# A change to a kernel

A Trainium2 kernel in Tile. Each change is traced through the code before it is run; then its result is given, and at the end why.

## The inputs

From the reference program:

~~~python
D_MODEL = 1024
BATCH = 1
SEQ = 2048
DEPTH = 1
D_MIX = D_MODEL
D_GLA = D_MIX // 2
D_MLA = D_MIX - D_GLA
GLA_HEADS = 4
GLA_DV = D_GLA // GLA_HEADS
GLA_DK = GLA_DV // 2
GLA_QK = GLA_HEADS * GLA_DK
GLA_GATE_RANK = 16
GLA_TAU = 16.0
GLA_CHUNK = 64
MLA_HEADS = 4
MLA_DV = D_MLA // MLA_HEADS
MLA_D_NOPE = 128
MLA_D_ROPE = 64
MLA_Q_RANK = 256
MLA_KV_RANK = 128
ROPE_THETA = 10000.0
Q_BLOCK = 128
RMS_EPS = 1e-6
LN_EPS = 1e-5
DEEPNORM_ALPHA = (2.0 * DEPTH) ** 0.25
DEEPNORM_BETA = (8.0 * DEPTH) ** -0.25
IN_SPLITS = (GLA_QK, GLA_QK, D_GLA, D_GLA, GLA_GATE_RANK, GLA_GATE_RANK,
             MLA_Q_RANK, MLA_KV_RANK, MLA_D_ROPE, D_MLA)
IN_COLS = sum(IN_SPLITS)
kernel_name = "hymba_gla_mla_deepnorm_encoder"
~~~

The reference program's inputs, by name, type and shape:

~~~text
x: float32 [1, 2048, 1024]
positions: int32 [1, 2048]
w_in: float32 [1, 1024, 2528]
gla_wg2_fwd: float32 [1, 16, 256]
gla_bg_fwd: float32 [1, 256]
gla_wg2_bwd: float32 [1, 16, 256]
gla_bg_bwd: float32 [1, 256]
gla_norm_g: float32 [1, 128]
mla_q_norm_g: float32 [1, 256]
mla_w_uq: float32 [1, 256, 768]
mla_kv_norm_g: float32 [1, 128]
mla_w_ukv: float32 [1, 128, 1024]
w_out: float32 [1, 1024, 1024]
ln_g: float32 [1, 1024]
ln_b: float32 [1, 1024]
~~~

## The kernel

This version passes the check below. Parts that the changes do not touch are left out, as marked.

~~~python
import math
from contextlib import ExitStack
import numpy as np
import concourse.bass as bass
import concourse.tile as tile
from concourse import mybir
F32 = mybir.dt.float32
F32R = mybir.dt.float32r
I32 = mybir.dt.int32
AF = mybir.ActivationFunctionType
ALU = mybir.AluOpType
AX = mybir.AxisListType
PSUM = bass.MemoryType.PSUM
DRAM = bass.MemoryType.DRAM
P = 128
S = 2048
D = 1024
NK = D // P
NCH = S // P
H = 4
NA = 1056
W_PIECES = ((2, 2, 2, 2), (2, 2, 2, 2), (2, 2, 2, 2))
A_GROUPS = ((0, 288), (288, 384), (672, 384))
QB = 512
NQB = S // QB
NKT = S // P
KW = P + 4
TAU_INV = 1.0 / 16.0
RMS_EPS = 1e-6
LN_EPS = 1e-5
ALPHA = 2.0 ** 0.25
QK_SCALE = 192.0 ** -0.5
EXP_LN = "natural_log_exp_and_others"
LATE_GATES = (NCH - 1, NCH - 2, 0)
STORE_POOL = (0, 1)
W_POOL = (3, 5)
RND = 1.5 * 2.0 ** 23
PV_MODE = "dpdpndpd"
PV_LAST = {14: "ddpdnddd", 15: "ddddnddd"}
def _trunc(v, bits):
    m, e = math.frexp(v)
    h = math.ldexp(math.floor(m * 2 ** bits), e - bits)
    return h, v - h
class K:
    def __init__(self, tc, ins, out):
        self.tc, self.nc, self.ins, self.out = tc, tc.nc, ins, out
    def hi(self, dst, src, eng="act"):
        nc = self.nc
        if eng == "act":
            return nc.scalar.activation(dst, src, AF.Copy).ins
        else:
            return nc.vector.tensor_copy(dst, src).ins
    def lo(self, dst, src, hi, eng="dve"):
        e = self.nc.vector if eng == "dve" else self.nc.gpsimd
        return e.tensor_tensor(dst, src, hi.bitcast(F32), ALU.subtract).ins
    def after(self, *ins):
        s = ExitStack()
        for i in ins:
            s.enter_context(self.tc.issue_after(i))
        return s
    def mm3(self, out, ah, al, bh, bl, start=True, stop=True):
        mm = self.nc.tensor.matmul
        mm(out, ah, bh, start=start, stop=False)
        mm(out, ah, bl, start=False, stop=False)
        return mm(out, al, bh, start=False, stop=stop).ins
    def rsqrt(self, pool, u, n, name):
        nc = self.nc
        l = pool.tile([P, n], F32, tag=f"rs_l{n}", name=f"{name}_l")
        y = pool.tile([P, n], F32, tag=f"rs_y{n}", name=f"{name}_y")
        t = pool.tile([P, n], F32, tag=f"rs_t{n}", name=f"{name}_t")
        r = pool.tile([P, n], F32, tag=f"rs_r{n}", name=f"{name}_r")
# ... lines 72 to 78 left out
    def load_w(self, pool, stage, src, ncols, tag, k, lo_eng="dve", hi_eng="act", bufs=None):
        wh = pool.tile([P, ncols], F32R, tag=f"{tag}h{k}", name=f"{tag}h{k}")
        wl = pool.tile([P, ncols], F32R, tag=f"{tag}l{k}", name=f"{tag}l{k}")
        st = stage.tile([P, ncols], F32, tag=f"st{ncols}", name=f"{tag}s{k}", bufs=bufs)
        self.nc.sync.dma_start(st, src)
        self.hi(wh, st, hi_eng)
        self.lo(wl, st, wh, lo_eng)
        return wh, wl
    def load_ws(self, pool, srcs, ncols, tag, on_pool=()):
        names = lambda p: [f"{tag}{p}{k}" for k in range(NK)]
        raw = [pool.tile([P, ncols], F32, tag=tag, name=n) for n in names("r")]
        for r, src in zip(raw, srcs):
            self.nc.sync.dma_start(r, src)
        yield
        wh = [pool.tile([P, ncols], F32R, tag=tag, name=n) for n in names("h")]
        W = []
        for k, n in enumerate(names("l")):
            wl = pool.tile([P, ncols], F32R, tag=tag, name=n)
            self.hi(wh[k], raw[k])
            self.lo(wl, raw[k], wh[k], "pool" if k in on_pool else "dve")
            W.append((wh[k], wl))
        yield W
    def load_x(self, c, name, n=1, parts=1):
        xs = []
        for j in range(n):
            xf = self.xfp.tile([P, NK, P], F32, tag="xf", name=f"{name}f{n * c + j}", bufs=2)
            for k in range(0, NK, NK // parts):
                ks = slice(k, k + NK // parts)
                self.nc.sync.dma_start(xf[:, ks], self.ins["xT"][n * c + j][:, ks])
            xs.append(xf)
        return xs
    def split_x(self, pool, xs, c, name, eng="pool", parts=1):
        n = len(xs)
        xh = pool.tile([P, NK, n, P], F32R, tag="xh", name=f"{name}h{c}", bufs=2)
        xl = pool.tile([P, NK, n, P], F32R, tag="xl", name=f"{name}l{c}", bufs=2)
        for j, xf in enumerate(xs):
            for k in range(0, NK, NK // parts):
                ks = slice(k, k + NK // parts)
                self.hi(xh[:, ks, j], xf[:, ks])
                self.lo(xl[:, ks, j], xf[:, ks], xh[:, ks, j], eng)
        return xh, xl
    def run(self):
        tc, nc, ins = self.tc, self.nc, self.ins
        with ExitStack() as top:
            cp = top.enter_context(tc.tile_pool(name="const", bufs=1))
            self.cp = cp
            dp = top.enter_context(tc.tile_pool(name="scr", bufs=1, space=DRAM))
            self.qd_s = [dp.tile([P, H * P], F32, name=f"qd_s{c}") for c in range(NCH)]
            self.oi_s = [dp.tile([P, H * P], F32, name=f"oi_s{c}") for c in range(NCH)]
            self.su_s = [dp.tile([P, H * P], F32, name=f"su_s{c}") for c in range(NCH)]
            self.u_s = [dp.tile([P, H * P], F32, name=f"u_s{c}") for c in range(NCH)]
            self.qa_s = [[dp.tile([P, H, QB], F32, name=f"q{p}_s{b}") for p in "hl"] for b in range(NQB)]
            self.qr_s = [[dp.tile([H, 64, QB], F32, name=f"r{p}_s{b}") for p in "hl"] for b in range(NQB)]
            self.gm_s = [dp.tile([P, H, QB], F32, name=f"gm_s{b}") for b in range(NQB)]
            self.oa_s = [dp.tile([P, H, P], F32, name=f"oa_s{c}") for c in range(NCH)]
            self.rope_s = [dp.tile([P, NCH, n, 32], F32, name=f"rope_s{n}") for n in (1, 2)]
            self.r_s = [dp.tile([1, QB], F32, name=f"r_s{i}") for i in range(NQB * H)]
            self.ob_s = [dp.tile([P, H, QB], F32, name=f"ob_s{b}") for b in range(NQB)]
            ident = cp.tile([P, P], F32, name="ident")
            self.ident = ident
            self.gkv_c = cp.tile([P, 1], F32, name="gkv_c")
            self.gn_c = cp.tile([P, 1], F32, name="gn_c")
            self.cw = cp.tile([P, NCH, 3, H], F32, name="cw")
            psum = ExitStack()
            pspool = lambda n: psum.enter_context(tc.tile_pool(name=n, bufs=2, space=PSUM, reuse_waits="tile"))
            self.gp, self.ip, self.tr = pspool("gp"), pspool("ip"), pspool("tr")
            self.xfp = top.enter_context(tc.tile_pool(name="xfp", bufs=2, reuse_waits="tile"))
            edge = top.enter_context(tc.tile_pool(name="edge", bufs=1, side="right"))
            edge.tile([P, 8], F32, name="edge")
            wgs = ExitStack()
            self.wgp = wgs.enter_context(tc.tile_pool(name="wgp", bufs=1, side="right"))
            self.xab = wgs.enter_context(tc.tile_pool(name="xab", bufs=2, side="right"))
# ... lines 151 to 153 left out
            self.wz = top.enter_context(tc.tile_pool(name="wz", bufs=2 * NK + 1, reuse_waits="tile"))
            bcs = ExitStack()
            self.wm = bcs.enter_context(tc.tile_pool(name="wm", bufs=2 * NK + 1, reuse_waits="tile"))
            self.bc = bcs.enter_context(tc.tile_pool(name="bc", bufs=1, reuse_waits="tile"))
            self.wl = bcs.enter_context(tc.tile_pool(name="wl", bufs=2, reuse_waits="tile"))
            self.late_gates()
            wgs.close()
            rp = top.enter_context(tc.tile_pool(name="res", bufs=1, side="right", reuse_waits="tile"))
            self.ckvT_h = rp.tile([P, NKT, KW], F32R, name="ckvT_h")
            self.ckvT_l = rp.tile([P, NKT, KW], F32R, name="ckvT_l")
            self.kr = rp.tile([P, NKT, KW], F32R, name="krs")
            self.vh = rp.tile([P, NKT, P], F32R, name="vh")
            self.vl = rp.tile([P, NKT, P], F32R, name="vl")
            self.vf = {k: rp.tile([P, P], F32, name=f"vf{k}") for k in range(NKT) if PV_MODE[k // 2] == "n"}
# ... lines 168 to 170 left out
            self.wof = top.enter_context(tc.tile_pool(name="wof", bufs=NK + 1, side="right", reuse_waits="tile"))
            self.attention()
    def setup_q(self, w1, ps):
        nc, ins, bc = self.nc, self.ins, self.bc
        for t, n in ((self.gkv_c, "gkv_col"), (self.gn_c, "gn_col")):
            nc.sync.dma_start(t, ins[n])
        gq = bc.tile([P, 2], F32, name="gq")
        nc.sync.dma_start(gq, ins["gq_col"])
        gkv_b = w1.tile([P, P], F32, tag="ckv", name="gkv_b")
        nc.sync.dma_start(gkv_b, ins["gkv_bc"])
        t1 = w1.tile([P, 2, 512], F32, tag="qa", name="wkr")
# ... lines 182 to 185 left out
        wqT = w1.tile([P, H, 256], F32, tag="gm", name="wqT")
        nc.sync.dma_start(wqT, ins["wqT"])
        nc.vector.tensor_scalar(gq, gq, QK_SCALE, None, ALU.mult)
        yield
        for ct in range(2):
            nc.scalar.activation(wqr[:, ct], wqr[:, ct], AF.Copy, scale=gq[:, ct:ct + 1])
        self.hi(self.wqr_h, wqr)
        self.lo(self.wqr_l, wqr, self.wqr_h, "pool")
        for ct in range(2):
            yield
            pa = ps.tile([P, 512], F32, tag="tr", name=f"pabs{ct}")
            for h in range(H):
                nc.tensor.matmul(pa[:, h * P:(h + 1) * P], wqT[:, h, ct * P:(ct + 1) * P], wkT[:, h], start=True,
                                 stop=True)
            wa = w1.tile([P, H, P], F32, tag="og", name=f"wabs{ct}", bufs=2)
# ... lines 201 to 204 left out
            self.lo(self.wabs_l[:, ct], wa, self.wabs_h[:, ct], "pool")
        yield
    def rope_angles(self, pos_i, pos_f, invf, hpi):
        V = self.nc.vector
        V.tensor_copy(pos_f, pos_i)
        A, n, r2 = self.sin[:, :, 1, :], self.sin[:, :, 0, :], self.cos
        V.tensor_tensor(A, pos_f[:, :, None].to_broadcast([P, NCH, 32]),
                        invf[:, None, :].to_broadcast([P, NCH, 32]), ALU.mult)
        yield
        def nround(mod):
            V.tensor_scalar(n, A, 1.0 / mod, RND, ALU.mult, ALU.add)
            V.tensor_scalar(n, n, RND, None, ALU.subtract)
        def take(dst, c):
            V.scalar_tensor_tensor(dst, n, -c, dst, ALU.mult, ALU.add)
# ... lines 219 to 227 left out
        take(r2, m4)
        yield
        p1, rest = _trunc(twopi, 15)
        p2, p3 = _trunc(rest, 15)
# ... lines 232 to 234 left out
        take(r2, p3)
        yield
        V.tensor_tensor(A, A, r2, ALU.add)
        nround(twopi)
        take(A, p1)
        take(A, p2)
        take(A, p3)
        yield
        V.tensor_scalar(A, A, 3.1415925, -3.1415925, ALU.min, ALU.max)
        V.memset(hpi, math.pi / 2)
        V.scalar_tensor_tensor(r2, A, -1.0, A, ALU.mult, ALU.max)
        yield
    def rope_tiles(self, pool, name):
        self.cos = pool.tile([P, NCH, 32], F32, name=f"cos{name}")
        self.sin = pool.tile([P, NCH, 2, 32], F32, name=f"sin{name}")
    def rope_tables(self, hpi):
        tc, nc, V = self.tc, self.nc, self.nc.vector
        keep = tc.keep_in_program_order
        keep(nc.scalar.activation(self.sin[:, :, 1, :], self.sin[:, :, 1, :], AF.Sin))
        keep(nc.scalar.activation(self.cos, self.cos, AF.Sin, scale=-1.0, bias=hpi))
        keep(nc.scalar.preload_act_table_set(EXP_LN))
        V.tensor_scalar(self.sin[:, :, 0, :], self.sin[:, :, 1, :], -1.0, None, ALU.mult)
        nc.sync.dma_start(self.rope_s[0][:, :, 0], self.cos)
        nc.sync.dma_start(self.rope_s[1], self.sin)
    def sweep_a(self):
        tc, nc, ins, cp = self.tc, self.nc, self.ins, self.cp
        with ExitStack() as ctx:
            wp = ctx.enter_context(tc.tile_pool(name="wa", bufs=1, reuse_waits="tile"))
            xp, ip, tr, gp = self.xab, self.ip, self.tr, self.gp
            wa = [[wp.tile([P, NA], F32R, name=f"wa{p}{k}") for p in "hl"] for k in range(NK)]
            mask = wp.tile([P, P], I32, name="mask")
            rmask = wp.tile([P, H, P], F32, name="rmask")
            wgm = wp.tile([98, 1], F32, name="wgm")
            wg = wp.tile([98, H, P], F32R, name="wg")
            lrs = [wp.tile([P, 98], F32R, name=f"lr{i}") for i in range(2)]
            qbh = [wp.tile([P, H, 2, P], F32R, name=f"qbh{i}") for i in range(1)]
            qbl = [wp.tile([P, H, 2, P], F32R, name=f"qbl{i}") for i in range(1)]
            Sb = wp.tile([P, H, P], F32, name="Sb")
            pos_i = wp.tile([P, NCH], I32, name="pos_i")
            pos_f = wp.tile([P, NCH], F32, name="pos_f")
            invf = wp.tile([P, 32], F32, name="invf")
            hpi = wp.tile([P, 1], F32, name="hpi")
# ... lines 277 to 283 left out
            with tc.tile_pool(name="sta", bufs=1, reuse_waits="tile") as sta:
                xf = self.load_x(NCH - 1, "xa", 1, 2)
                xcur = self.split_x(xp, xf, NCH - 1, "xa", "dve", 2)
                wgf = sta.tile([98, H * P], F32, name="wgf")
                wgh = sta.tile([98, H * P], F32R, name="wgh")
                W, wdone = wa, []
                for g, (c0, n) in enumerate(A_GROUPS):
                    k = 0
                    for m in W_PIECES[g]:
                        st = sta.tile([P, m, n], F32, name=f"was{g}_{k}")
# ... lines 294 to 312 left out
            g1 = ctx.enter_context(tc.tile_pool(name="g1", bufs=1))
# ... lines 314 to 316 left out
            for i in range(NCH + 1):
# ... lines 318 to 339 left out
                for g, (c0, n) in enumerate(A_GROUPS):
                    if i == 0 and g == 2:
                        pt = gp.tile([P, 1024], F32, tag="gp", name=f"ipa{c}_{g}")
                    else:
                        pt = ip.tile([P, 512], F32, tag="ip", name=f"ipa{c}_{g}")
# ... lines 345 to 351 left out
                    if g == 0:
                        lr = lrs[i % 2]
                        with self.after(*(wdone[7][:1] if i == 0 else ())):
                            self.hi(lr[:, 0:32], pt[:, 0:32])
                            self.hi(lr[:, 64:96], pt[:, 0:32])
                            self.lo(lr[:, 32:64], pt[:, 0:32], lr[:, 0:32])
                        q2 = g1.tile([P, H, 2, 64], F32, tag="q2", name=f"q2_{c}", bufs=2)
# ... lines 359 to 361 left out
                    elif g == 1:
                        k2 = g1.tile([P, H, 2, 64], F32, tag="k2", name=f"k2_{c}", bufs=2)
                        self.hi(k2, pt[:, 0:256].rearrange("p (h o d) -> p h o d", h=H, o=1)
                                .to_broadcast([P, H, 2, 64]))
                        VV = g1.tile([P, H, 2, P], F32R, tag="VV", name=f"VV_{c}", bufs=2)
# ... lines 367 to 375 left out
                if 3 <= i < 3 + 5:
                    with self.after(cur["zdone"]):
                        next(rope)
                if i == 8:
                    self.rope_tables(hpi)
# ... lines 381 to 384 left out
    def gate(self, c, xh, xl, pool, wide=False):
        if wide:
            pg = self.gp.tile([P, 2, 512], F32, tag="gp", name=f"ipg{c}")[:, 0]
        else:
            pg = self.ip.tile([P, 512], F32, tag="ip", name=f"ipg{c}")
        for k in range(NK):
            self.mm3(pg, xh[:, k, 0], xl[:, k, 0], self.wgate[k][0], self.wgate[k][1],
                     start=(k == 0), stop=(k == NK - 1))
        u = self.silu(pool, pg, [P, 512], "gs" if pool is not self.wl else "ub", f"{c}")
        self.store(c).dma_start(self.u_s[c], u)
    def store(self, c):
        return self.nc.gpsimd if c in STORE_POOL else self.nc.sync
    def t512(self, d, name, dt=F32, bufs=1):
        return d["g1"].tile([P, H, P], dt, tag=name, name=f"{name}_{d['c']}", bufs=bufs)
    def ga_lrT(self, d):
        nc, c = self.nc, d["c"]
        tp = d["tr"].tile([P, 512], F32, tag="tr", name=f"lrT{c}")
        nc.tensor.transpose(tp[:98, :P], d["lr"].bitcast(F32), self.ident)
        d["lrT"] = d["g1"].tile([98, P], F32R, tag="lrT", name=f"lrTs{c}")
        self.hi(d["lrT"], tp[:98, :P])
    def ga_z(self, d):
        nc, c = self.nc, d["c"]
        V, Ac = nc.vector, nc.scalar
        rmask = d["rmask"]
        z = d["tr"].tile([P, 512], F32, tag="tr", name=f"z{c}")
# ... lines 410 to 422 left out
        cl = d["g1"].tile([P, 3, H], F32, tag="cl", name=f"cl{c}")
# ... lines 424 to 434 left out
    def ga_qk(self, d):
        nc, c = self.nc, d["c"]
        V = nc.vector
        f2 = lambda t: t.rearrange("p h t -> p (h t)")
        qbh, qbl = d["qbh"], d["qbl"]
        qT = d["tr"].tile([P, H, P], F32, tag="tr", name=f"qT{c}")
        for h in range(H):
            nc.tensor.transpose(qT[:, h], d["q2"][:, h].rearrange("p a d -> p (a d)"), self.ident)
        kT = d["tr"].tile([P, H, P], F32, tag="tr", name=f"kT{c}")
# ... lines 444 to 458 left out
    def ga_kt(self, d):
        nc, c = self.nc, d["c"]
        kt = d["tr"].tile([P, H, P], F32, tag="tr", name=f"kt{c}")
        for h in range(H):
            nc.tensor.transpose(kt[:, h], d["kd"][:, h], self.ident)
        kth = self.t512(d, "kth", dt=F32R)
        ktl = self.t512(d, "ktl", dt=F32R)
        self.hi(kth, kt)
        self.lo(ktl, kt, kth)
        d.update(kth=kth, ktl=ktl)
    def ga_intra(self, d):
        nc, c = self.nc, d["c"]
        Ap = d["gp"].tile([P, H, 2, P], F32, tag="gp", name=f"Ap{c}")
# ... lines 472 to 481 left out
    def ga_av(self, d):
        nc, c = self.nc, d["c"]
        mm = nc.tensor.matmul
        Ah, Al, VV = d["Ah"], d["Al"], d["VV"]
        Op = d["gp"].tile([P, H, 2, P], F32, tag="gp", name=f"Op{c}")
        for h in range(H):
            mm(Op[:, h], Ah[:, h], VV[:, h], start=True, stop=False)
            mm(Op[:, h, 0], Al[:, h], VV[:, h, 0], start=False, stop=True)
        oi = self.t512(d, "oi", bufs=2)
        nc.scalar.activation(oi, Op[:, :, 1], AF.Copy)
        nc.vector.tensor_tensor(oi, Op[:, :, 0], oi, ALU.add)
        self.store(c).dma_start(self.oi_s[c], oi.rearrange("p h t -> p (h t)"))
    def ga_state(self, d):
        nc, c = self.nc, d["c"]
        mm, V, G = nc.tensor.matmul, nc.vector, nc.gpsimd
        f2 = lambda t: t.rearrange("p h t -> p (h t)")
        kth, ktl, VV, Sb, cw = d["kth"], d["ktl"], d["VV"], d["Sb"], self.cw[:, c]
        Up = d["gp"].tile([P, H, 2, P], F32, tag="gp", name=f"Up{c}")
# ... lines 500 to 515 left out
    def late_gates(self):
        tc, nc, ins, bc = self.tc, self.nc, self.ins, self.bc
# ... lines 518 to 520 left out
        self.xch = bc.tile([P, NK, 2, P], F32R, name="xch")
        self.xcl = bc.tile([P, NK, 2, P], F32R, name="xcl")
        self.wqr_h = bc.tile([P, 2, 256], F32R, name="wqr_h")
        self.wqr_l = bc.tile([P, 2, 256], F32R, name="wqr_l")
        self.wabs_h = bc.tile([P, 2, H, P], F32R, name="wabs_h")
        self.wabs_l = bc.tile([P, 2, H, P], F32R, name="wabs_l")
        wm = self.load_ws(self.wm, [ins["wB"][k, :, 512:960] for k in range(NK)], 448, "wm")
        wz = self.load_ws(self.wz, [ins["wB"][k, :, 960:1472] for k in range(NK)], 512, "wz", (3,))
        next(wm)
        self.xlate.append(self.split_x(self.xab, self.xraw, NCH - 2, "xb", "dve"))
        next(wz)
        xc = self.load_x(0, "xc", 2)
        self.Wm = next(wm)
        self.gate(NCH - 1, *self.xlate[0], self.wl)
        self.split_c(xc[0], 0, "dve")
        self.gate(NCH - 2, *self.xlate[1], self.wl, True)
        self.split_c(xc[1], 1, "dve")
        self.Wz = next(wz)
    def split_c(self, xf, j, eng="pool"):
        self.hi(self.xch[:, :, j], xf)
        self.lo(self.xcl[:, :, j], xf, self.xch[:, :, j], eng)
    def sweep_c(self):
        tc, nc, ins = self.tc, self.nc, self.ins
        with ExitStack() as ctx:
            w1 = ctx.enter_context(tc.tile_pool(name="wk2", bufs=1, reuse_waits="tile"))
            sm = ctx.enter_context(tc.tile_pool(name="smc", bufs=2, reuse_waits="tile"))
            ip, tr, gp = self.ip, self.tr, self.gp
            Wm, Wz = self.Wm, self.Wz
            NST = NCH // 2
            Sf = w1.tile([64, H, P], F32, name="Sf")
# ... lines 551 to 553 left out
            G = [dict(c=c, Sf=Sf, w1=w1, sm=sm, tr=tr, gp=gp) for c in range(NCH)]
            self.gb_load(G[0])
            with tc.high_priority(300):
                self.gb_prep(G[0])
            setup = self.setup_q(w1, tr)
            next(setup)
            L = None
            for st in range(NST):
                qb, qo = st // 2, (st % 2) * 256
                c0, c1 = 2 * st, 2 * st + 1
                cqT_h = w1.tile([P, 2, 2, P], F32R, tag="cqT_h", name=f"cqT_h{st}")
                cqT_l = w1.tile([P, 2, 2, P], F32R, tag="cqT_l", name=f"cqT_l{st}")
# ... lines 566 to 570 left out
                def lat(j, hooks):
                    c = cur[j]["c"]
                    pm = ip.tile([P, 512], F32, tag="ip", name=f"ipm{c}")
                    for k in range(NK):
                        self.mm3(pm[:, :448], xh[:, k, j], xl[:, k, j], Wm[k][0], Wm[k][1],
                                 start=(k == 0), stop=(k == NK - 1))
                        for f in hooks.get(k, ()):
                            f()
                    self.ml_norm(cur[j], pm)
                def prep1():
                    with self.after(*((L["tdone"][0], L["qdone"]) if L else ())):
                        self.gb_prep(G[c1])
                last = st == NST - 1
# ... lines 584 to 593 left out
                else:
                    for k in (1, 3, 5):
                        zhooks[k] += [lambda: next(setup)]
                self.gb_load(G[c1])
                lat(0, hooks)
# ... lines 599 to 613 left out
                pz = gp.tile([P, H, 256], F32, tag="gp", name=f"pz{st}")
# ... lines 615 to 623 left out
                if st == 0:
                    split(xs[0], 0, "dve")
                gm = self.silu(w1, pz, [P, H, 256], "gm", f"{st}")
                nc.sync.dma_start(self.gm_s[qb][:, :, qo:qo + 256], gm)
                if last:
                    self.absorb(cur[1])
# ... lines 630 to 638 left out
                L = cur[1]
    def absorb(self, d):
        nc, st, w1 = self.nc, d["st"], d["w1"]
        qb, qo = st // 2, (st % 2) * 256
        pq = self.gp.tile([P, H, 256], F32, tag="gp", name=f"pq{st}")
# ... lines 644 to 649 left out
        qh = w1.tile([P, H, 256], F32R, tag="qa", name=f"qah{st}", bufs=1)
        ql = w1.tile([P, H, 256], F32R, tag="gm", name=f"qal{st}", bufs=1)
# ... lines 652 to 655 left out
    def store_qr(self, d):
        st = d["st"]
        qb, qo = st // 2, (st % 2) * 256
        for t, dst in zip(d["qrT"], self.qr_s[qb]):
            for pr in range(2):
                self.nc.sync.dma_start(
                    dst[2 * pr:2 * pr + 2, :, qo:qo + 256].rearrange("h d t -> (h d) t"),
                    t[:, pr].rearrange("p a t -> p (a t)").bitcast(F32))
    def silu(self, pool, g, shape, tag, name):
        nc = self.nc
        t = pool.tile(shape, F32, tag=tag, name=f"{tag}{name}", bufs=2 if tag == "ub" else 1)
        nc.scalar.activation(t, g, AF.Exp, scale=-1.0)
        nc.scalar.activation(t, t, AF.Ln, bias=1.0)
        nc.scalar.activation(t, t, AF.Exp, scale=-1.0)
        nc.vector.tensor_tensor(t, g, t, ALU.mult)
        return t
    def gb_load(self, d):
        nc, c = self.nc, d["c"]
        f2 = lambda t: t.rearrange("p h t -> p (h t)")
        SU = self.wl.tile([P, H, P], F32, tag="SU", name=f"SU{c}")
        nc.sync.dma_start(f2(SU), self.su_s[c])
        qd = self.wl.tile([P, H, P], F32, tag="qdb", name=f"qdb{c}")
        nc.sync.dma_start(f2(qd), self.qd_s[c])
        oi = self.wl.tile([P, H, P], F32, tag="oib", name=f"oib{c}")
        nc.sync.dma_start(f2(oi), self.oi_s[c])
        u = self.wl.tile([P, H, P], F32, tag="ub", name=f"ub{c}")
        nc.sync.dma_start(f2(u), self.u_s[c])
        d.update(SU=SU, qd=qd, oi=oi, u=f2(u))
    def gb_prep(self, d):
        nc, c, w1, Sf, SU, qd = self.nc, d["c"], d["w1"], d["Sf"], d["SU"], d["qd"]
        V, G = nc.vector, nc.gpsimd
        cw = self.cw[0:64, c]
        M = w1.tile([64, H, P], F32, tag="Mb", name=f"Mb{c}")
# ... lines 689 to 692 left out
        qh = w1.tile([P, H, P], F32R, tag="qhb", name=f"qhb{c}")
        ql = w1.tile([P, H, P], F32R, tag="qlb", name=f"qlb{c}")
        self.hi(qh, qd)
        self.lo(ql, qd, qh)
        MM = w1.tile([P, H, 2, P], F32R, tag="MMb", name=f"MMb{c}")
# ... lines 698 to 701 left out
    def gb_inter(self, d):
        nc, c, qh, ql, MM, oi = self.nc, d["c"], d["qh"], d["ql"], d["MM"], d["oi"]
        mm, V = nc.tensor.matmul, nc.vector
        Op = d["gp"].tile([P, H, 2, P], F32, tag="gp", name=f"Ob{c}")
# ... lines 706 to 710 left out
        d["og"] = sq = d["w1"].tile([P, H, P], F32, tag="og", name=f"og{c}", bufs=2)
        nc.scalar.activation(sq, oi, AF.Square)
        ss = d["sm"].tile([P, H], F32, tag="ss", name=f"ss{c}")
        V.tensor_reduce(ss, sq, AX.X, ALU.add)
        V.tensor_scalar(ss, ss, 1.0 / P, RMS_EPS, ALU.mult, ALU.add)
        d["r"] = self.rsqrt(d["sm"], ss, H, f"rg{c}")
    def gb_norm(self, d):
        nc, c, r, oi, og = self.nc, d["c"], d["r"], d["oi"], d["og"]
        u3 = d["u"].rearrange("p (h d) -> p h d", h=H)
        for h in range(H):
            nc.vector.scalar_tensor_tensor(og[:, h], oi[:, h], r[:, h:h + 1], u3[:, h], ALU.mult, ALU.mult)
    def gb_out(self, d):
        nc, c = self.nc, d["c"]
        ot = d["tr"].tile([P, H, P], F32, tag="tr", name=f"ot{c}")
        for h in range(H):
            nc.tensor.transpose(ot[:, h], d["og"][:, h], self.ident)
        oT = d["w1"].tile([P, H, P], F32, tag="oT", name=f"oT{c}", bufs=1)
        nc.scalar.activation(oT, ot, AF.Copy, scale=self.gn_c[:, 0:1])
        nc.sync.dma_start(self.oa_s[c], oT)
    def ml_norm(self, d, pm):
        nc, c, w1, sm = self.nc, d["c"], d["w1"], d["sm"]
        V, Ac = nc.vector, nc.scalar
        sq = w1.tile([P, 256], F32, tag="sqm", name=f"sqm{c}")
        ss = sm.tile([P, 2], F32, tag="ssm", name=f"ssm{c}")
        Ac.activation(sq, pm[:, 0:256], AF.Square, accum_out=ss[:, 0:1])
        Ac.activation(sq[:, 0:P], pm[:, 256:384], AF.Square, accum_out=ss[:, 1:2])
        V.tensor_scalar(ss[:, 0:1], ss[:, 0:1], 1.0 / 256, RMS_EPS, ALU.mult, ALU.add)
        V.tensor_scalar(ss[:, 1:2], ss[:, 1:2], 1.0 / 128, RMS_EPS, ALU.mult, ALU.add)
        r = self.rsqrt(sm, ss, 2, f"rm{c}")
        cq = w1.tile([P, 256], F32, tag="cq", name=f"cq{c}")
        Ac.activation(cq, pm[:, 0:256], AF.Copy, scale=r[:, 0:1])
        ckv = self.vf[c] if c in self.vf else w1.tile([P, P], F32, tag="ckv", name=f"ckv{c}")
        Ac.activation(ckv, pm[:, 256:384], AF.Copy, scale=r[:, 1:2])
        kr = w1.tile([P, 1, 64], F32, tag="krf", name=f"krf{c}")
        self.rope(kr, pm[:, 384:448].rearrange("p (h d) -> p h d", h=1), c, 1, w1)
        krs = w1.tile([P, 2, 64], F32R, tag="krs", name=f"krs{c}")
        act = self.hi(krs[:, 0], kr[:, 0])
        d["ndone"] = act, self.lo(krs[:, 1], kr[:, 0], krs[:, 0])
        if c not in self.vf:
            self.hi(self.vh[:, c], ckv)
            self.lo(self.vl[:, c], ckv, self.vh[:, c])
        d.update(cq=cq, ckv=ckv, krs=krs)
    def ml_T(self, d):
        nc, c, j = self.nc, d["c"], d["j"]
        tp = d["tr"].tile([P, 4, P], F32, tag="tr", name=f"tm{c}")
        nc.tensor.transpose(tp[:, 0], d["cq"][:, 0:P], self.ident)
        nc.tensor.transpose(tp[:, 1], d["cq"][:, P:2 * P], self.ident)
        nc.tensor.transpose(tp[:, 2], d["ckv"], self.ident)
        nc.tensor.transpose(tp[:, 3], d["krs"].rearrange("p a d -> p (a d)").bitcast(F32), self.ident)
        self.hi(d["cqT_h"][:, :, j], tp[:, 0:2])
        self.lo(d["cqT_l"][:, :, j], tp[:, 0:2], d["cqT_h"][:, :, j])
        self.hi(self.ckvT_h[:, c, :P], tp[:, 2])
        dve = self.lo(self.ckvT_l[:, c, :P], tp[:, 2], self.ckvT_h[:, c, :P])
        d["tdone"] = self.hi(self.kr[:, c, :P], tp[:, 3]), dve
    def ml_q(self, d):
        c, j, w1 = d["c"], d["j"], d["w1"]
        pq = d["tr"].tile([P, 512], F32, tag="tr", name=f"pqr{c}")
        for ct in range(2):
            self.mm3(pq[:, :256], d["cqT_h"][:, ct, j], d["cqT_l"][:, ct, j], self.wqr_h[:, ct], self.wqr_l[:, ct],
                     start=(ct == 0), stop=(ct == 1))
        qr = w1.tile([P, H, 64], F32, tag="qrf", name=f"qrf{c}")
        with self.tc.high_priority(300):
            d["qdone"] = self.rope(qr, pq[:, :256].rearrange("p (h d) -> p h d", h=H), c, H, w1)
        d["qr"] = qr
    def ml_qT(self, d):
        nc, c, j = self.nc, d["c"], d["j"]
        tq = d["tr"].tile([P, 4, P], F32, tag="tr", name=f"tq{c}")
        for pr in range(2):
            nc.tensor.transpose(tq[:, pr], d["qr"][:, 2 * pr:2 * pr + 2].rearrange("p h d -> p (h d)"), self.ident)
        if j == 0:
            d["qrT"] += [d["w1"].tile([P, 2, 2, P], F32R, tag=f"qrT{p}", name=f"qrT{p}{d['st']}") for p in "hl"]
        self.hi(d["qrT"][0][:, :, j], tq[:, 0:2])
        self.lo(d["qrT"][1][:, :, j], tq[:, 0:2], d["qrT"][0][:, :, j])
    def rope(self, dst, src, c, n, pool):
        V = self.nc.vector
        t = pool.tile([P, n, 2, 32], F32, tag=f"rope{n}", name=f"rope{n}_{c}")
        s4 = src.rearrange("p h (a d) -> p h a d", a=2)
        d4 = dst.rearrange("p h (a d) -> p h a d", a=2)
        cos = self.cos[:, c, None, :].to_broadcast([P, 2 * n, 32])
        V.tensor_tensor(dst.rearrange("p h (a d) -> p (h a) d", a=2),
                        src.rearrange("p h (a d) -> p (h a) d", a=2), cos, ALU.mult)
        sin = self.sin[:, c]
        for a in range(2):
            V.tensor_tensor(t[:, :, a], s4[:, :, 1 - a], sin[:, None, a].to_broadcast([P, n, 32]), ALU.mult)
        return V.tensor_tensor(d4, d4, t, ALU.add).ins
    def attention(self):
        tc, nc = self.tc, self.nc
        mm = nc.tensor.matmul
        V, G, Ac = nc.vector, nc.gpsimd, nc.scalar
        LEAD = 3
        NP = NKT // 2
        with ExitStack() as ctx:
            qp = self.wz
            sp = ctx.enter_context(tc.tile_pool(name="sp", bufs=NP + LEAD + 1, reuse_waits="tile"))
            bp = ctx.enter_context(tc.tile_pool(name="bp", bufs=2, reuse_waits="tile"))
            pM = ctx.enter_context(tc.tile_pool(name="pM", bufs=1, space=PSUM, reuse_waits="tile"))
            pO = ctx.enter_context(tc.tile_pool(name="pO", bufs=2, space=PSUM, reuse_waits="tile"))
            pX = ctx.enter_context(tc.tile_pool(name="pX", bufs=1, space=PSUM, reuse_waits="tile"))
            pS = ctx.enter_context(tc.tile_pool(name="pS", bufs=2, space=PSUM, reuse_waits="tile"))
            blocks = [(h, b) for b in range(NQB) for h in range(H)]
            stt = {}
            def fetch(i):
                h, b = blocks[i]
                q = []
                for p, src in zip("hl", self.qa_s[b]):
                    q.append(qp.tile([P, QB], F32R, tag="wz", name=f"q{p}{i}"))
                    nc.sync.dma_start(q[-1].bitcast(F32), src[:, h])
                for p, src in zip("hl", self.qr_s[b]):
                    q.append(qp.tile([P, QB], F32R, tag="wz", name=f"r{p}{i}"))
                    for r in (slice(0, 64), slice(64, 128)):
                        nc.sync.dma_start(q[-1][r].bitcast(F32), src[h])
                stt[i] = dict(q=q, s=[None] * NP)
            def s_pair(i, j):
                d = stt[i]
                qh, ql, rh, rl = d["q"]
                ps = pS.tile([P, 2, QB], F32, tag="pS", name=f"pS{i}_{j}")
                for e in range(2):
                    kh, kl, kr = (t[:, 2 * j + e, :P] for t in (self.ckvT_h, self.ckvT_l, self.kr))
                    mm(ps[:, e], kh, qh, start=True, stop=False)
                    mm(ps[:, e], kh, ql, start=False, stop=False)
                    mm(ps[:, e], kl, qh, start=False, stop=False)
                    mm(ps[:, e], kr, rh, start=False, stop=False)
                    self.smi = mm(ps[:, e], kr, rl, start=False, stop=True).ins
                s = sp.tile([P, 2, QB], F32, tag="s", name=f"s{i}_{j}")
                d["copy"] = self.cpi = Ac.activation(s, ps, AF.Copy).ins
                src = s if i == 0 else ps
                if j > 0:
                    if j == 1:
                        d["rm"] = self.xfp.tile([P, 2, QB], F32, tag="xf", name=f"rm{i}")
                    self.mxi = V.tensor_tensor(d["rm"], src, d["s"][0] if j == 1 else d["rm"], ALU.max).ins
                d["s"][j] = s
                if j == NP - 1:
                    rm = d["rm"]
                    V.tensor_tensor(rm[:, 0], rm[:, 0], rm[:, 1], ALU.max)
            def max_cols(i, behind):
                d = stt[i]
                x = pX.tile([P, 4, P], F32, tag="x", name=f"mx{i}")
                with self.after(*behind):
                    for e in range(4):
                        nc.tensor.transpose(x[:, e], d["rm"][:, 0, e * P:(e + 1) * P], self.ident)
                d["mc"] = bp.tile([P, 4], F32, tag="mc", name=f"mc{i}")
                V.tensor_reduce(d["mc"], x, AX.X, ALU.max)
            def max_rows(i, behind):
                d = stt[i]
                d["mb"] = mb = pM.tile([P, QB], F32, tag="mb", name=f"mb{i}")
                with self.after(*behind):
                    for e in range(4):
                        nc.tensor.transpose(mb[:, e * P:(e + 1) * P], d["mc"][:, e:e + 1].to_broadcast([P, P]),
                                            self.ident)
            def pv_pair(i, j):
                d = stt[i]
                s = d["s"][j]
                V.tensor_tensor(s, s, d["mb"][:, None, :].to_broadcast([P, 2, QB]), ALU.subtract)
                Ac.activation(s, s, AF.Exp)
                mode = PV_LAST.get(i, PV_MODE)[j]
                if mode != "n":
                    ph = bp.tile([P, 2, QB], F32R, tag="ph", name=f"ph{i}_{j}")
                    pl = bp.tile([P, 2, QB], F32R, tag="pl", name=f"pl{i}_{j}")
                    d["act"] = self.hi(ph, s)
                    lo = self.lo(pl, s, ph, "pool" if mode == "p" else "dve")
                if j == 0:
                    d["acc"] = bp.tile([P, 2, QB], F32, tag="acc", name=f"acc{i}")
                    d["o"] = pO.tile([P, QB], F32, tag="o", name=f"o{i}")
                    d["s0"] = s
                else:
                    with self.after(*([lo] if mode == "p" else [])):
                        d["pool"] = G.tensor_tensor(d["acc"], d["s0"] if j == 1 else d["acc"], s, ALU.add).ins
                if j == NP - 1:
                    fin = finish(i)
                    next(fin)
                for e in range(2):
                    kt = 2 * j + e
                    if mode == "n":
                        l = mm(d["o"], self.vf[kt], s[:, e], start=(kt == 0), stop=(kt == NKT - 1)).ins
                    else:
                        l = self.mm3(d["o"], self.vh[:, kt], self.vl[:, kt], ph[:, e], pl[:, e],
                                     start=(kt == 0), stop=(kt == NKT - 1))
                self.pvi = l
                if j == NP - 1:
                    self.pv_end = d["act"], d["pool"]
                    for dt in FIN:
                        todo[NP * i + j + dt] = fin
                elif NP * i + j in todo:
                    next(todo.pop(NP * i + j))
            def finish(i):
                h, b = blocks[i]
                d = stt.pop(i)
                acc = d["acc"]
                G.tensor_tensor(acc[:, 0], acc[:, 0], acc[:, 1], ALU.add)
                yield
                oh = bp.tile([P, QB], F32R, tag="ofh", name=f"ofh{i}", bufs=1)
                ol = bp.tile([P, QB], F32R, tag="ofl", name=f"ofl{i}", bufs=1)
                with self.after(self.cpi):
                    self.hi(oh, d["o"])
                self.lo(ol, d["o"], oh)
                x = pX.tile([P, 4, P], F32, tag="x", name=f"sx{i}")
                with self.after(self.pvi):
                    for e in range(4):
                        nc.tensor.transpose(x[:, e], acc[:, 0, e * P:(e + 1) * P], self.ident)
                rc = bp.tile([P, 4], F32, tag="rc", name=f"rc{i}")
                V.tensor_reduce(rc, x, AX.X, ALU.add)
                V.reciprocal(rc, rc)
                nc.sync.dma_start(self.r_s[i].rearrange("o (e p) -> p (o e)", p=P), rc)
                gm = bp.tile([P, QB], F32, tag="gm", name=f"gma{i}", bufs=1)
                nc.sync.dma_start(gm, self.gm_s[b][:, h])
                rb = bp.tile([P, QB], F32, tag="rb", name=f"rb{i}", bufs=1)
                nc.sync.dma_start(rb, self.r_s[i].to_broadcast([P, QB]))
                yield
                y = pX.tile([P, QB], F32, tag="x", name=f"y{i}")
                hs = slice(h * P, (h + 1) * P)
                with self.after(self.pvi, self.mxi):
                    self.mm3(y, wv_h[:, hs], wv_l[:, hs], oh, ol)
                    V.tensor_tensor(gm, gm, rb, ALU.mult)
                V.tensor_tensor(gm, y, gm, ALU.mult)
                nc.sync.dma_start(self.ob_s[b][:, h], gm)
                yield
            nb = len(blocks)
            todo, FIN = {}, (1, 7)
            wo = self.wo = []
            fetch(0)
            fetch(1)
            wv = bp.tile([P, H * P], F32, tag="ofh", name="wvf", bufs=1)
            nc.sync.dma_start(wv, self.ins["wv"])
            wv_h = bp.tile([P, H * P], F32R, name="wv_h", bufs=1)
            wv_l = bp.tile([P, H * P], F32R, name="wv_l", bufs=1)
            Ac.activation(wv, wv, AF.Copy, scale=self.gkv_c[:, 0:1])
            self.hi(wv_h, wv)
            self.lo(wv_l, wv, wv_h, "pool")
            for t in range(nb * NP + NP + LEAD):
                i, j = divmod(t, NP)
                if i < nb:
                    if j == 4 and 1 <= i <= NK:
                        wo.append(self.wof.tile([P, D], F32, tag="wo", name=f"wof{i - 1}"))
                        nc.sync.dma_start(wo[-1], self.ins["wO"][i - 1])
                    s_pair(i, j)
                    if j == 1 and i > 0:
                        max_rows(i - 1, [self.smi])
                    if j == 4 and i + 2 < nb:
                        fetch(i + 2)
                t2 = t - NP - LEAD
                w = t - nb * NP
                if w == 3 - NP:
                    op = OutProj(self, ctx, qp, bp, sp, pS, pO)
                    first = [op.load(0)]
                elif w == 0:
                    first.append(op.load(1))
                if w >= 0 and w < NK:
                    op.split(w)
                if t2 >= 0:
                    pv_pair(*divmod(t2, NP))
                if j == 0 and 0 < i <= nb:
                    max_cols(i - 1, [self.pvi] if t2 >= 0 else [])
                    if i == nb:
                        max_rows(i - 1, [])
                if w >= 1 and w <= NK:
                    for o in first:
                        op.part(o, w - 1)
            closing = [todo[t2] for t2 in sorted(todo)]
            next(closing[0])
            for o in first:
                op.load_res(o)
            for o in first:
                op.residual(o, 0)
                op.residual(o, 1)
                op.finish(o)
            with self.after(*self.pv_end):
                nxt = op.load(2)
            op.load_res(nxt)
            for c in range(2, NCH):
                o = nxt
                if c < NCH - 1:
                    with self.after(*self.pv_end):
                        nxt = op.load(c + 1)
                    op.load_res(nxt)
                op.product(o)
                op.finish(o)
                if c == 4:
                    next(closing[1])
class OutProj:
    def __init__(self, kern, ctx, qp, bp, sp, ps, ps2):
        self.k, self.nc, self.qp, self.bp, self.sp, self.ps, self.ps2 = kern, kern.nc, qp, bp, sp, ps, ps2
        self.sm = ctx.enter_context(kern.tc.tile_pool(name="smo", bufs=2, reuse_waits="tile"))
        self.W = []
        self.ln = None
    def slot(self, name, dt=F32):
        return self.sp.tile([P, 2, 512], dt, tag="s", name=name)
    def split(self, k):
        kern = self.k
        wf = kern.wo[k]
        wh = self.slot(f"woh{k}", F32R).rearrange("p a d -> p (a d)")
        kern.hi(wh, wf)
        wl = kern.wof.tile([P, D], F32R, tag="wo", name=f"wol{k}")
        kern.lo(wl, wf, wh, "pool" if k in W_POOL else "dve")
        self.W.append((wh, wl))
    def load(self, c):
        kern, nc = self.k, self.nc
        of = kern.xfp.tile([P, 2, 4, P], F32, tag="xf", name=f"of{c}")
        nc.sync.dma_start(of[:, 0], kern.oa_s[c])
        nc.sync.dma_start(of[:, 1], kern.ob_s[c // 4][:, :, (c % 4) * P:(c % 4 + 1) * P])
        oh, ol = [], []
        for j in range(2):
            oh.append(self.qp.tile([P, 4, P], F32R, tag="wz", name=f"oh{c}_{j}"))
            ol.append(self.qp.tile([P, 4, P], F32R, tag="wz", name=f"ol{c}_{j}"))
            kern.hi(oh[j], of[:, j])
            kern.lo(ol[j], of[:, j], oh[j], "pool")
        return dict(c=c, oh=oh, ol=ol)
    def load_res(self, o):
        c = o["c"]
        o["xr"] = self.bp.tile([P, 2, 512], F32, tag="pl", name=f"xr{c}")
        self.nc.sync.dma_start(o["xr"], self.k.ins["x"][c * P:(c + 1) * P].rearrange("p (a d) -> p a d", a=2))
    def part(self, o, k, ns=(0, 1)):
        wh, wl = self.W[k]
        if "ps" not in o:
            ps = self.ps.tile([P, 2, 512], F32, tag="pS", name=f"po{o['c']}")
            o["ps"] = [ps[:, 0], ps[:, 1]]
        for n in ns:
            self.k.mm3(o["ps"][n], o["oh"][k // 4][:, k % 4], o["ol"][k // 4][:, k % 4], wh[:, n * 512:(n + 1) * 512],
                       wl[:, n * 512:(n + 1) * 512], start=(k == 0), stop=(k == NK - 1))
    def product(self, o):
        o["ps"] = [self.ps2.tile([P, 512], F32, tag="o", name=f"pn{o['c']}"),
                   self.ps.tile([P, 2, 512], F32, tag="pS", name=f"po{o['c']}")[:, 0]]
        for n in range(2):
            for k in range(NK):
                self.part(o, k, (n,))
            self.residual(o, n)
    def residual(self, o, n):
        nc, c = self.nc, o["c"]
        if n == 0:
            o["rr"] = self.bp.tile([P, 2, 512], F32, tag="acc", name=f"rr{c}")
            o["bn"] = self.sm.tile([P, 2, 6], F32, tag="bn", name=f"bn{c}")
        rr = o["rr"][:, n]
        nc.vector.scalar_tensor_tensor(rr, o["xr"][:, n], ALPHA, o["ps"][n], ALU.mult, ALU.add)
        nc.vector.bn_stats(o["bn"][:, n], rr)
    def finish(self, o):
        kern, nc, sm = self.k, self.nc, self.sm
        V, Ac = nc.vector, nc.scalar
        c, rr = o["c"], o["rr"]
        if self.ln is None:
            self.ln = [self.slot(n) for n in ("lng", "lnb")]
            for t, n in zip(self.ln, ("ln_g", "ln_b")):
                nc.sync.dma_start(t, kern.ins[n].rearrange("p (a d) -> p a d", a=2))
        mv = sm.tile([P, 2], F32, tag="mv", name=f"mv{c}")
        u = sm.tile([P, 1], F32, tag="u", name=f"u{c}")
        V.bn_aggr(mv, o["bn"])
        V.tensor_scalar(u, mv[:, 1:2], LN_EPS, None, ALU.add)
        for n in range(2):
            V.scalar_tensor_tensor(rr[:, n], rr[:, n], mv[:, 0:1], self.ln[0][:, n], ALU.subtract, ALU.mult)
        rs = kern.rsqrt(sm, u, 1, f"ln{c}")
        for n in range(2):
            V.scalar_tensor_tensor(rr[:, n], rr[:, n], rs, self.ln[1][:, n], ALU.mult, ALU.add)
            nc.sync.dma_start(kern.out[c * P:(c + 1) * P, n * 512:(n + 1) * 512], rr[:, n])
def layouts(inputs):
    g = {k: np.asarray(v) for k, v in inputs.items()}
    x = g["x"][0]
    w = g["w_in"][0]
    cols = np.cumsum([0, 256, 256, 512, 512, 16, 16, 256, 128, 64, 512])
    q, k, v, gate, lrf, lrb, cq, ckv, kr, mg = (slice(cols[i], cols[i + 1]) for i in range(10))
    cat = lambda *s: np.concatenate([w[:, t] for t in s], axis=1)
    a = {}
    a["x"] = x
    a["xT"] = x.reshape(NCH, P, NK, P).transpose(0, 3, 2, 1)
    a["wA"] = cat(lrf, lrb, q, k, v).reshape(NK, P, NA)
    a["wB"] = cat(gate, cq, ckv, kr, mg).reshape(NK, P, 1472)
    a["wO"] = g["w_out"][0].reshape(NK, P, D)
    wg = np.zeros((32, H, 2, 64), np.float32)
    wg[0:16, :, 0] = g["gla_wg2_fwd"][0].reshape(16, H, 64)
    wg[16:32, :, 1] = g["gla_wg2_bwd"][0].reshape(16, H, 64)
    bg = np.stack([g["gla_bg_fwd"][0].reshape(H, 64), g["gla_bg_bwd"][0].reshape(H, 64)], axis=1)
    wg, bg = wg.reshape(32, H * P), bg.reshape(1, H * P)
    a["wg"] = np.concatenate([wg, wg, wg, bg, bg], axis=0)
    wgm = np.zeros((98, 1), np.float32)
    wgm[64:96] = -1.0
    wgm[97] = -1.0
    a["wgm"] = wgm
    a["gn_col"] = g["gla_norm_g"][0].reshape(P, 1)
    a["gq_col"] = g["mla_q_norm_g"][0].reshape(2, P).T
    gkv = g["mla_kv_norm_g"][0]
    a["gkv_col"] = gkv.reshape(P, 1)
    a["gkv_bc"] = np.broadcast_to(gkv[None, :], (P, P))
    uq = g["mla_w_uq"][0].reshape(256, H, 192)
    a["wqT"] = uq[:, :, :128].transpose(2, 1, 0)
    a["wqr"] = uq[:, :, 128:].reshape(2, P, 256).transpose(1, 0, 2)
    ukv = g["mla_w_ukv"][0].reshape(128, H, 256)
    a["wkT"] = ukv[:, :, :128].transpose(2, 1, 0)
    a["wv"] = ukv[:, :, 128:].reshape(P, H * P)
    a["pos"] = g["positions"].reshape(NCH, P).T
# ... lines 1097 to 1107 left out
def build(nc, arrays):
    aps = {n: nc.dram_tensor(f"{n}_dram", t.shape, mybir.dt.from_np(t.dtype), kind="ExternalInput").ap()
           for n, t in arrays.items()}
    out = nc.dram_tensor("out_dram", (S, D), F32, kind="ExternalOutput").ap()
    with tile.TileContext(nc) as tc:
        K(tc, aps, out).run()
def kernel(**inputs):
    import concourse.bacc as bacc
    from concourse.bass_utils import run_bass_kernel_spmd
    nc = bacc.Bacc("TRN2", target_bir_lowering=False, num_devices=1)
    arrays = layouts(inputs)
    build(nc, arrays)
    r = run_bass_kernel_spmd(nc, [{f"{n}_dram": t for n, t in arrays.items()}], core_ids=[0])
    return r.results[0]["out_dram"].reshape(1, S, D)
~~~

## The check

Each version is built for the chip and then run in the instruction-level simulator with its race detector on. The run must end, and the outputs must be finite and agree with the reference within bounds. A version can fail by a data race, a semaphore race, a deadlock, NaN or inf, wrong values, a read of memory that it has not written, or a refusal by the build. The simulator fills memory that was never written with NaN and refuses most reads of bytes that still belong to an earlier tile. Tile gives a tile its slot at its first write; tiles of one tag take their slots in the order in which the code first writes them, while other ready work may be reordered; a deadlock over slots is found when the kernel is built.

## Change 1, to the kernel above

~~~diff
--- before.py
+++ after.py
@@ -841,7 +841,7 @@
                 d["s"][j] = s
                 if j == NP - 1:
                     rm = d["rm"]
-                    V.tensor_tensor(rm[:, 0], rm[:, 0], rm[:, 1], ALU.max)
+                    self.half = V.tensor_tensor(rm[:, 0], rm[:, 0], rm[:, 1], ALU.max).ins
             def max_cols(i, behind):
                 d = stt[i]
                 x = pX.tile([P, 4, P], F32, tag="x", name=f"mx{i}")
@@ -849,7 +849,7 @@
                     for e in range(4):
                         nc.tensor.transpose(x[:, e], d["rm"][:, 0, e * P:(e + 1) * P], self.ident)
                 d["mc"] = bp.tile([P, 4], F32, tag="mc", name=f"mc{i}")
-                V.tensor_reduce(d["mc"], x, AX.X, ALU.max)
+                self.mci = V.tensor_reduce(d["mc"], x, AX.X, ALU.max).ins
             def max_rows(i, behind):
                 d = stt[i]
                 d["mb"] = mb = pM.tile([P, QB], F32, tag="mb", name=f"mb{i}")
@@ -891,13 +891,14 @@
                     for dt in FIN:
                         todo[NP * i + j + dt] = fin
                 elif NP * i + j in todo:
-                    next(todo.pop(NP * i + j))
+                    fin = todo.pop(NP * i + j)
+                    ending.extend(fin for _ in range(next(fin)))
             def finish(i):
                 h, b = blocks[i]
                 d = stt.pop(i)
                 acc = d["acc"]
                 G.tensor_tensor(acc[:, 0], acc[:, 0], acc[:, 1], ALU.add)
-                yield
+                yield 0
                 oh = bp.tile([P, QB], F32R, tag="ofh", name=f"ofh{i}", bufs=1)
                 ol = bp.tile([P, QB], F32R, tag="ofl", name=f"ofl{i}", bufs=1)
                 with self.after(self.cpi):
@@ -915,17 +916,19 @@
                 nc.sync.dma_start(gm, self.gm_s[b][:, h])
                 rb = bp.tile([P, QB], F32, tag="rb", name=f"rb{i}", bufs=1)
                 nc.sync.dma_start(rb, self.r_s[i].to_broadcast([P, QB]))
-                yield
-                y = pX.tile([P, QB], F32, tag="x", name=f"y{i}")
+                yield 0
+                y = pM.tile([P, QB], F32, tag="mb", name=f"y{i}")
                 hs = slice(h * P, (h + 1) * P)
-                with self.after(self.pvi, self.mxi):
+                with self.after(self.pvi, self.half):
                     self.mm3(y, wv_h[:, hs], wv_l[:, hs], oh, ol)
                     V.tensor_tensor(gm, gm, rb, ALU.mult)
-                V.tensor_tensor(gm, y, gm, ALU.mult)
+                yield 1
+                with self.after(self.mci):
+                    V.tensor_tensor(gm, y, gm, ALU.mult)
                 nc.sync.dma_start(self.ob_s[b][:, h], gm)
-                yield
+                yield 0
             nb = len(blocks)
-            todo, FIN = {}, (1, 7)
+            todo, ending, FIN = {}, [], (1, 6)
             wo = self.wo = []
             fetch(0)
             fetch(1)
@@ -962,6 +965,8 @@
                     max_cols(i - 1, [self.pvi] if t2 >= 0 else [])
                     if i == nb:
                         max_rows(i - 1, [])
+                if ending:
+                    next(ending.pop())
                 if w >= 1 and w <= NK:
                     for o in first:
                         op.part(o, w - 1)
@@ -985,6 +990,7 @@
                 op.product(o)
                 op.finish(o)
                 if c == 4:
+                    next(closing[1])
                     next(closing[1])
 class OutProj:
     def __init__(self, kern, ctx, qp, bp, sp, ps, ps2):
~~~

### Trace

1. The diff, hunk by hunk.
 - `s_pair`: the handle of the closing `max` on `rm` is kept as `self.half`; same operands.
 - `max_cols`: the handle of the reduce into `mc` is kept as `self.mci`.
 - `pv_pair`: the `todo` pop now adds `fin` to `ending` as many times as the yielded number says.
 - `finish`, first yield: yields 0.
 - `finish`, tail: `y` moves from pool `pX`, tag "x", to pool `pM`, tag "mb" (one slot). The order edge changes from `self.mxi` to `self.half`. A new `yield 1` sits before the final multiply, which gets an edge to `self.mci`. The last yield gives 0.
 - `todo, ending, FIN = {}, [], (1, 6)`: third stage one pair earlier.
 - Main loop: `if ending: next(ending.pop())` after the `max_cols` block.
 - Closing: a second `next(closing[1])` at `c == 4`.

2. Generator bookkeeping. `finish` now has four stops: 0, 0, 1, 0. The first `next(fin)` is in `pv_pair` at `j == NP - 1`; the second and third come from `todo`; the fourth from `ending`. In `ending.extend(fin for _ in range(next(fin)))`, the outermost `range(next(fin))` is evaluated at once, giving no entry for 0 and one for 1. `fin` is a local of that call, and `extend` consumes it before it can change. `ending` is bound before the loop begins. The last stop is a yield, so no StopIteration arises.

3. Keys of `todo`. With NP = 8, block i writes 8i+8 and 8i+13, i.e. pairs (i+1, 0) and (i+1, 5). Neither has j = 7, so the `elif` reaches both, and no two blocks share a key. Block 14 gives 120 and 125, both at or below the last pair 127. Block 15 gives 128 and 133, left over: `closing` has exactly those two entries, both the same generator. `next(closing[0])` runs stage two; the two calls at `c == 4` run stage three and the multiply. Nothing is skipped.

4. Times. Pair index T is issued at t = T + 11. Stage three of block i is at t = 8i + 24 = 8(i+3). For i = 0: t = 24. The order there is `s_pair(3,0)`, `pv_pair(1,5)` with `y0` written, `max_cols(2)`, then the multiply reading `y0`. At t = 25, `max_rows(2)` writes `mb2`. A middle trip, i = 7: t = 80, `y7`, `max_cols(9)`, multiply, `mb9` at t = 81.

5. Question: does `y` overwrite `mb` while the subtraction still reads it? At t = 24 the slot holds `mb1`, written at t = 17. `pv_pair(1,6)` and `pv_pair(1,7)`, at t = 25 and 26, still read `d["mb"][:, None, :]`. They are traced after the write to `y0`. `y0` is a separate tile of the tag, so its matmuls must wait for the release of `mb1`, which depends on every accessor, the later two included. The access is therefore ordered, and the question becomes one of a cycle.

6. Can the subtractions of (1,6) and (1,7) be held up by `y0`? Their inputs are `s[6]`, `s[7]`, whose copies come from t = 14 and 15, and `mb1`, already written. Neither `s` nor `mb1` depends on `y0`. No `issue_after` names a matmul of `y`: `self.pvi` is set only from `l` in `pv_pair`, `self.smi` only in `s_pair`. So `y0` may be deferred behind them while they run. The same shape exists for `mb2`, first written at t = 25 before the read at t = 26.

7. Follow the chain the other way. `mb2` waits for the release of `y0`, hence for the multiply. The multiply waits for `y0`, the product `gm`*`rb`, and `self.mci`. At that point `self.mci` is the reduce of `max_cols(2)`, whose transposes read `rm` of block 2 and follow pair (1,5). `max_cols(2)` writes `pX`, whose order is `mx1` (t = 16), `sx0` (t = 19), `mx2` (t = 24); `y` no longer stands in that line. `sx0` is freed by its reduce at t = 19. Nothing here needs `mb2`.

8. The score pool: 12 slots of tag "s". `s_pair(3,3)`, index 27, needs the slot of index 15, pair (1,7), which does not need `y0`. `s_pair(3,4)` needs index 16, pair (2,0), which needs `mb2` and so `y0`'s multiply. `y0` needs `oh`, `ol`, made from `d["o"]` of block 0 after a copy issued by t = 19; all earlier. No cycle closes.

9. Stage-two buffers with one slot. `oh`, `ol` and `gm` of block i+1 are written at t = 8i+27, after the last reads of block i's at 8i+24 in program order. The store to `ob_s` ends `gm`. No dependency runs backward.

10. Last trips. `y13`: key 117, t = 128, i = 16 = nb. Here `pv_pair(14,5)` writes `y13`, then `max_cols(15, ...)`, then `max_rows(15, [])` writes `mb15`, and only afterwards does `ending` read `y13`. Question: does `mb15` replace `y13` before the read? The multiply is an accessor of `y13`, so the release waits for it, as in step 5. The multiply needs `mc15`'s reduce, not `mb15`; no cycle. `y14`: t = 136, after `mb15`, which is read until t = 138; the same deferral. There `i` = 17, so no `max_cols`; `self.mci` is block 15's, long defined. `y15` at `c == 4` follows `y14`.

11. First use of the handles. `self.half` is set by `s_pair(0,7)` at t = 7, `self.mci` at t = 8; first used at t = 24. `self.half` at t = 24 is block 2's from t = 23, an earlier instruction, so its edge points backward. In the `after` block, `mm3` follows `pvi` and the DVE multiply follows `half`.

12. Operands. `y` is [P, 512] fp32, 2 KiB, one bank, the same as `mb`; PSUM stays 1+2+1+4 = 8 banks. The multiply has one PSUM input, `y`; the Trainium skill's page "PSUM — Partial Sum Buffer" permits at most one per VectorE instruction. `mm3` opens with start=True, and that page says the first matmul of a group clears the bank's written bits, so remnants of `mb` transposes are not added.

13. Output data. `ob_s[3]` for block 15 is stored at `c == 4`; the loop has by then issued `load(5)`. Rows 12 to 15 read it first through `load(12)`, later in the code. Values are computed by the same arithmetic.

14. Weighing. The riskiest access is `y13` sharing the single `pM` slot with `mb14` and `mb15`, its read traced after the next tile's write. It is closed by `V.tensor_tensor(gm, y, gm, ALU.mult)` being an accessor that the tile's release waits for, with no input that depends on `mb15`. No fault was reached; the residual risk is the builder's slot scheduling. The forecast is a pass.

Verdict before the run: it passes the check (chance of passing: 87 in 100).

### Result

The version passed the check.

## Why change 1 passed

A near version produced NaN or inf:

~~~text
NonfiniteError: ob_s3_181 has 16384 nan elements, 25%
~~~

From that version to this one:

~~~diff
--- before.py
+++ after.py
@@ -892,6 +892,6 @@
                         todo[NP * i + j + dt] = fin
                 elif NP * i + j in todo:
-                    self.fin = todo.pop(NP * i + j)
-                    next(self.fin)
+                    fin = todo.pop(NP * i + j)
+                    ending.extend(fin for _ in range(next(fin)))
             def finish(i):
                 h, b = blocks[i]
@@ -899,5 +899,5 @@
                 acc = d["acc"]
                 G.tensor_tensor(acc[:, 0], acc[:, 0], acc[:, 1], ALU.add)
-                yield
+                yield 0
                 oh = bp.tile([P, QB], F32R, tag="ofh", name=f"ofh{i}", bufs=1)
                 ol = bp.tile([P, QB], F32R, tag="ofl", name=f"ofl{i}", bufs=1)
@@ -917,5 +917,5 @@
                 rb = bp.tile([P, QB], F32, tag="rb", name=f"rb{i}", bufs=1)
                 nc.sync.dma_start(rb, self.r_s[i].to_broadcast([P, QB]))
-                yield
+                yield 0
                 y = pM.tile([P, QB], F32, tag="mb", name=f"y{i}")
                 hs = slice(h * P, (h + 1) * P)
@@ -923,11 +923,11 @@
                     self.mm3(y, wv_h[:, hs], wv_l[:, hs], oh, ol)
                     V.tensor_tensor(gm, gm, rb, ALU.mult)
-                yield
+                yield 1
                 with self.after(self.mci):
                     V.tensor_tensor(gm, y, gm, ALU.mult)
                 nc.sync.dma_start(self.ob_s[b][:, h], gm)
-                yield
+                yield 0
             nb = len(blocks)
-            todo, FIN = {}, (1, 6)
+            todo, ending, FIN = {}, [], (1, 6)
             wo = self.wo = []
             fetch(0)
@@ -964,8 +964,8 @@
                 if j == 0 and 0 < i <= nb:
                     max_cols(i - 1, [self.pvi] if t2 >= 0 else [])
-                    if i > 2:
-                        next(self.fin)
                     if i == nb:
                         max_rows(i - 1, [])
+                if ending:
+                    next(ending.pop())
                 if w >= 1 and w <= NK:
                     for o in first:
~~~

The easiest place to break is the last stage of the tail blocks, because the third stage of `finish` is now cut in two and something must always resume it. Stage three of block i falls at t = 8i + 24.

The near version resumed it with `next(self.fin)` inside `if j == 0 and 0 < i <= nb:`. That works for blocks 0 to 13, at `i` = 3 to 16. Block 14 writes `y14` at t = 136, where `i` = 17 and the branch is not entered. Block 15 is resumed in the closing code. So block 14 never runs `nc.sync.dma_start(self.ob_s[b][:, h], gm)`, and head 2 of `ob_s[3]` keeps its NaN fill.

The message agrees: `load` reads 128 x 4 x 128 = 65,536 elements of `ob_s[3]`, and one head is 16,384, or 25%. Which `load` raised it is not named; likely the first, `load(12)`.

The passing version puts block 14's generator in `ending` when `yield 1` returns, and `if ending: next(ending.pop())` stands outside the branch, so t = 136 is served. The deciding rule comes from the code, with the check's NaN fill exposing the omission. The shared `pM` slot holds because the multiply is an accessor of `y`, which the release of the tile must wait for.

The trace in hindsight. The forecast was right. Steps 2, 3 and 10 decided it: every generator gets its fourth `next`, block 15 is left to the two closing calls, and `y14` comes at t = 136 with `i` = 17. Step 10 noted that no `max_cols` runs there, the exact condition that left the near version's block 14 unstored, while `ending` is still emptied. Recounting the keys 117, 125, 128 and 133, the 12 "s" slots and the 8 PSUM banks gives the same numbers.

The result settles for this build the doubt left in step 14 about slot scheduling on `pM`; it settles nothing about a chip. The decisive steps rest on printed lines.

To carry over. When a change splits the last stage of a software-pipelined generator, run the resume condition by hand for the final blocks, whose trips lie past the main range, and confirm that each output store is still issued.
